# A change to a kernel

A Trainium2 kernel in Tile for eight cores. Each change is traced through the code before it is run; then its result is given, and at the end why.

## The inputs

From the reference program:

~~~python
D_MODEL = 2048
BATCH = 1
SEQ = 512
DEPTH = 1
POOL_WINDOWS = (2, 4, 8, 16)
POOL_GROUPS = 4
POOL_GROUP_DIM = D_MODEL // 16
POOL_WIDTH = POOL_GROUPS * POOL_GROUP_DIM
GDN_HEAD_DIM = 128
GDN_HEADS = (3 * D_MODEL // 8) // GDN_HEAD_DIM
GDN_WIDTH = GDN_HEADS * GDN_HEAD_DIM
GDN_CONV = 4
GDN_CHUNK = 64
LRU_BLOCK_DIM = 128
LRU_WIDTH = D_MODEL - POOL_WIDTH - GDN_WIDTH
LRU_BLOCKS = LRU_WIDTH // LRU_BLOCK_DIM
LRU_CONV = 4
LRU_C = 8.0
IN_SIZES = (POOL_WIDTH, GDN_WIDTH, GDN_WIDTH, GDN_WIDTH, GDN_WIDTH, GDN_HEADS, GDN_HEADS, LRU_WIDTH, LRU_WIDTH)
IN_COLS = POOL_WIDTH + 4 * GDN_WIDTH + 2 * GDN_HEADS + 2 * LRU_WIDTH
D_FF = 3 * D_MODEL
FFN_CONV = 3
EPS = 1e-6
kernel_name = 'hymba_pool_gdn_rglru_convffn'
~~~

The reference program's inputs, by name, type and shape, before any split over the cores:

~~~text
x: bfloat16 [1, 512, 2048]
norm1_w: bfloat16 [1, 2048]
w_in: bfloat16 [1, 2048, 5132]
pool_w: bfloat16 [1, 4, 128, 128]
pool_b: bfloat16 [1, 4, 128]
pool_scale: bfloat16 [1, 512]
gdn_conv_w: bfloat16 [1, 4, 2304]
gdn_a_log: bfloat16 [1, 6]
gdn_dt_bias: bfloat16 [1, 6]
gdn_norm_w: bfloat16 [1, 128]
lru_conv_w: bfloat16 [1, 4, 768]
lru_conv_b: bfloat16 [1, 768]
lru_wa: bfloat16 [1, 6, 128, 128]
lru_ba: bfloat16 [1, 768]
lru_wx: bfloat16 [1, 6, 128, 128]
lru_bx: bfloat16 [1, 768]
lru_lambda: bfloat16 [1, 768]
w_out: bfloat16 [1, 2048, 2048]
norm2_w: bfloat16 [1, 2048]
ffn_up: bfloat16 [1, 2048, 12288]
ffn_conv_w: bfloat16 [1, 3, 6144]
ffn_down: bfloat16 [1, 6144, 2048]
final_norm_w: bfloat16 [2048]
~~~

## The kernel

This version passes the check below. Parts that the changes do not touch are left out, as marked.

~~~python
import numpy as np
import ml_dtypes
from concourse import mybir
import concourse.bass as bass
from concourse.mybir import AluOpType as A, ActivationFunctionType as F
BF = mybir.dt.bfloat16
F32 = mybir.dt.float32
GROUPS = [list(range(8))]
ALL8 = ("core_a", "core_b", "hbm")
LEVELS = (1, 2, 4, 8, 16, 32, 64)
EPS = 1e-6
def input_shard_spec():
# ... lines 13 to 18 left out
def const_tables():
    p = np.arange(128)[:, None]
    q = np.arange(128)[None, :]
    ident = (p == q)
    cb1 = np.stack([ident, p <= q], 1).astype(ml_dtypes.bfloat16)
    masks = []
    for b in LEVELS:
        masks.append(((p // b) % 2 == 0) & (q // b == p // b + 1))
    for b in LEVELS[:-1]:
        masks.append(((q // b) % 2 == 0) & (p // b == q // b + 1))
    cb2 = np.stack(masks, 1).astype(ml_dtypes.bfloat16)
# ... lines 30 to 40 stand in the diff
        absel[h, h, 0] = 1
        absel[6 + h, h, 1] = 1
    band = np.zeros((8, 128, 3, 256))
    for c in range(8):
        w, base, t0 = (2, 4, 8, 16)[c % 4], 192 * (c // 4), 256 * (c // 4)
# ... lines 46 to 49 left out
    return dict(cb1=cb1, cb2=cb2, sel=sel.astype(ml_dtypes.bfloat16), m16=m16, absel=absel,
                band=band.astype(ml_dtypes.bfloat16))
def kernel(tc, ins, outs):
    nc = tc.nc
    out = outs[0][0]
    V, S, G, T = nc.vector, nc.scalar, nc.gpsimd, nc.tensor
    dma = nc.sync.dma_start
    tabs = {k: nc.inline_tensor(v, name="tab_" + k) for k, v in const_tables().items()}
    pid = nc.sync.partition_id()
    h6 = pid % 6
# ... lines 60 to 63 left out
    win = ins["w_in"][0].rearrange("(k p) f -> p k f", p=128)
    up = ins["ffn_up"][0].rearrange("(k p) f -> p k f", p=128)
# ... lines 66 to 69 left out
    ):
        cnt = [0]
        def bank(i, dtype=F32, shape=None):
            cnt[0] += 1
            if shape is None:
                shape = [128, 512] if dtype == F32 else [128, 1024]
            return pp.tile(shape, dtype, name="bk%d_%d" % (i, cnt[0]), tag="bank%d" % i)
        rot = [0]
        def mm(dtype=F32, shape=None):
            rot[0] = (rot[0] + 1) % 4
            return bank(rot[0], dtype, shape)
        kt = lambda shape, dtype, name: keep.tile(shape, dtype, name=name, tag=name)
        cb1 = kt([128, 2, 128], BF, "cb1")
        ident, trib = cb1[:, 0, :], cb1[:, 1, :]
        ones = kt([128, 128], BF, "ones")[:]
        onesf = kt([128, 128], F32, "onesf")[:]
        sel = kt([128, 4, 64], BF, "sel")
        m16 = kt([64, 64], F32, "m16")
        absel = kt([12, 2], F32, "absel")
# ... lines 89 to 94 left out
        PT = kt([128, 25], F32, "PT")
        y2_all = kt([128, 16, 512], BF, "y2_all")
        yl_all = y2_all[:, 0:8]
        yp_all = y2_all[:, 8:12].rearrange("p a f -> p (a f)").rearrange("p (r t) -> p r t", r=8)
        n2r = kt([2, 128], BF, "n2r")
        yg_all = kt([128, 8, 512], BF, "yg_all")
        x1_all = [kt([128, 8, 512], BF, "x1_all%d" % m) for m in range(2)]
        ss_all = kt([8, 512], F32, "ss_all")
        xr64 = kt([64, 8, 256], BF, "xr64")
        xo = kt([64, 8, 256], BF, "xo")
        wout = kt([128, 16, 256], BF, "wout")
        upw = [[kt([128, 16, 256], BF, "upw%d_%d" % (gv, i)) if i < 1 else None for i in range(3)] for gv in range(2)]
# ... lines 107 to 117 stand in the diff
        wb = {n: et([128, 16, 128], BF, "w_" + n) for n in ("q", "k", "v", "xr")}
        cb2 = et([128, 13, 128], BF, "cb2")
        band = et([128, 3, 256], BF, "band")
        poolw = et([128, 128], BF, "poolw")
# ... lines 122 to 127 left out
        xin = ins["x"][0]
        for h in range(2):
            dma(out=xt[64 * h:64 * h + 64, :], in_=xin[:, 1024 * h:1024 * h + 1024])
        S.dma_start(out=cb1[:], in_=tabs["cb1"][:, :, :])
        S.dma_start(out=n1r[:], in_=ins["norm1_w"][0].rearrange("(k p) -> k p", p=128))
        S.preload_act_table_set("natural_log_exp_and_others")
        c0 = 128 * h6
        dma(out=wab[:], in_=win[:, :, 3584:3596])
        dma(out=wb["k"][:], in_=win[:, :, bass.ds(1280 + 128 * h6, 128)])
        dma(out=prmA[0:12, :], in_=ins["gdn_conv_w"][0].rearrange("t (j h c) -> t j h c", j=3, c=128)[:, :, bass.ds(h6, 1), :].rearrange("t j a c -> (t j a) c"))
        dma(out=prmA[12:16, :], in_=ins["lru_conv_w"][0][:, bass.ds(c0, 128)])
        dma(out=absel[:], in_=tabs["absel"][:, bass.ds(h6, 1), :].rearrange("p a b -> p (a b)"))
        dma(out=alog[:, 0:1], in_=ins["gdn_a_log"][0:1, bass.ds(h6, 1)].partition_broadcast(128).rearrange("p a b -> p (a b)"))
        dma(out=alog[:, 1:2], in_=ins["gdn_dt_bias"][0:1, bass.ds(h6, 1)].partition_broadcast(128).rearrange("p a b -> p (a b)"))
        def load_up(gv, i, t):
            dma(out=t[:], in_=up[:, :, bass.ds(6144 * gv + 256 * i + 768 * pid, 256)])
        def load_w(name, src):
            wb[name] = et([128, 16, 128], BF, "w_" + name)
            dma(out=wb[name][:], in_=src)
        G.memset(onesf, 1.0)
        G.memset(ones, 1.0)
# ... lines 149 to 151 left out
        V.memset(eps_t[:, 2:3], float(np.log(0.5)))
        V.memset(eps_t[:, 3:4], float(np.log(128.0 ** -0.5)))
        eps1, one1, lnhalf, lnq, eps4 = (eps_t[:, i:i + 1] for i in range(5))
        cc_cm = tc.collective(
            replica_groups=GROUPS,
            shared_outs=[hT[0][:], hT[1][:], rs[:], ab_all[:], xo[:], yl_all, yp_all, yg_all[:], x1_all[0][:], x1_all[1][:], ss_all[:]],
# ... lines 158 to 160 left out
        def bcast(dst, src, **kw):
            s = next(sems)
            inc = cc.remote_dma_broadcast_einops(dst, src, remote_sem=s, **kw)
            cc.wait_inc(s, inc, acquire=[dst])
# ... lines 165 to 170 left out
        S.activation(sq[:], xt[:], F.Square, accum_out=ssx[:])
        V.tensor_tensor(fold[:], ident[:, 0:64], ident[:, 64:128], A.add)
        pst = [bank(6, BF), bank(4, BF)]
        pn = bank(5, BF)
        for b in range(8):
            T.transpose(pst[b // 4][:, 128 * (b % 4):128 * (b % 4) + 128], xt[:, 128 * b:128 * b + 128], ident)
            if b == 3:
                T.transpose(pn[:, 0:16], n1r[:], ident[0:16, 0:16])
# ... lines 179 to 183 left out
        for i in range(2):
            bcast(hT[i][:], hTm[i][:].rearrange("p b h r -> p (b h) r"), repeat="R p k f -> S p R k f")
        V.tensor_scalar(fss[:], fold[:], ssx[:], None, A.mult)
        pss0 = bank(5)
        T.matmul(pss0[:, 0:64], lhsT=onesf, rhs=fss[:], start=True, stop=True)
        S.activation(lrs[:], pss0[:, 0:64], F.Ln, scale=1.0 / 2048, bias=eps1)
        S.activation(rso[:], lrs[:], F.Exp, scale=-0.5)
        bcast(rs[:], rso[:], repeat="R p f -> S p R f")
        psab = bank(7)
        for k in range(16):
            T.matmul(psab[0:12, 0:64], lhsT=wab[:, k, :], rhs=hTm[(k % 8) // 4][:, k % 4, k // 8, :], start=(k == 0), stop=(k == 15))
        abm = et([12, 64], F32, "abm")
# ... lines 196 to 215 stand in the diff
        dg = et([128, 16, 128], BF, "dg")
        for j in (1, 0, 2):
            for t in range(4):
                V.tensor_scalar(dg[:, 4 * j + t, :], ident, PA[:, 3 * t + j:3 * t + j + 1], None, A.mult)
        for t in range(4):
            V.tensor_scalar(dg[:, 12 + t, :], ident, PA[:, 12 + t:13 + t], None, A.mult)
        col = lambda i: PT[:, i:i + 1]
        raw = {}
        for n in ("k", "q", "v", "xr"):
            raw[n] = et([128, 515], BF, "raw_" + n)
            G.memset(raw[n][:, 0:3], 0.0)
        pj = {}
        korder = [k for i in range(2) for k in range(16) if (k % 8) // 4 == i]
        def proj_part(n, a, b):
            if a == 0:
                pj[n] = mm()
            for i in range(a, b):
                k = korder[i]
                T.matmul(pj[n][:], lhsT=wb[n][:, k, :], rhs=hT[(k % 8) // 4][:, :, (k % 4) * 2 + k // 8, :], start=(i == 0), stop=(i == 15))
        def evac_raw(n):
            V.tensor_tensor(raw[n][:, 3:515], pj[n][:], rsf, A.mult)
        pcv_ = {}
        def conv4(name, j):
            p = mm()
            for t in range(4):
# ... lines 241 to 253 stand in the diff
            dma(out=wout[:], in_=ins["w_out"][0].rearrange("(k p) f -> p k f", p=128))
            dma(out=n2r[:], in_=ins["norm2_w"][0].rearrange("(k p) -> k p", p=128)[bass.ds(2 * pid, 2), :])
            dma(out=sel[:], in_=tabs["sel"][:, :, :])
# ... lines 257 to 281 stand in the diff
            for i in range(a, b):
                k = korder[i]
                T.matmul(pj["pool"][:, 0:320], lhsT=wb["pool"][:, k, :], rhs=hT[(k % 8) // 4][:, bass.ds(3 * thalf, 5), (k % 4) * 2 + k // 8, :],
                         start=(i == 0), stop=(i == 15))
# ... lines 286 to 293 stand in the diff
                units[ui[0]]()
                ui[0] += 1
        proj_part("k", 0, 12)
        gs = et([128, 20, 4], F32, "gs")
        gb = et([128, 3, 4], BF, "gb")
        gcol = lambda i: gs[:, i, :]
# ... lines 300 to 309 stand in the diff
        V.tensor_copy(al[:, 0:2], alog[:])
        S.activation(al[:, 2:3], al[:, 0:1], F.Exp)
        V.tensor_scalar(al[:, 3:4], al[:, 2:3], -1.0, None, A.mult)
        V.tensor_scalar(gcol(XA), pabv[:, :, 0], al[:, 1:2], None, A.add)
        V.tensor_scalar(gcol(NB), pabv[:, :, 1], -1.0, 80.0, A.mult, A.min)
        V.tensor_scalar(gcol(XN), gcol(XA), -1.0, None, A.mult)
        V.tensor_tensor(gcol(AB), gcol(XA), gcol(XN), A.max)
        S.activation(gcol(E1), gcol(AB), F.Exp, scale=-1.0)
        S.activation(gcol(EB), gcol(NB), F.Exp)
        S.activation(gcol(L1), gcol(E1), F.Ln, bias=one1)
        S.preload_act_table_set("silu_and_others")
        V.scalar_tensor_tensor(gcol(SPL), gcol(XA), 0.0, gcol(L1), A.max, A.add)
        V.tensor_scalar(gcol(GG), gcol(SPL), al[:, 3:4], None, A.mult)
        V.tensor_copy(gb[:, 0, :], gcol(GG))
        V.tensor_copy(gcol(GH), gb[:, 0, :])
        V.tensor_tensor(gb[:, 1, :], gcol(GG), gcol(GH), A.subtract)
# ... lines 326 to 333 stand in the diff
        for i in range(2):
            T.matmul(pg[:, 4:8], lhsT=ones, rhs=gb[:, i, :], start=(i == 0), stop=(i == 1))
        pgr = bank(6)
        for n in range(4):
            for i in range(2):
                T.matmul(pgr[:, 128 * n:128 * n + 128], lhsT=gb[:, i, n:n + 1].to_broadcast([128, 128]), rhs=trib, start=(i == 0), stop=(i == 1))
        pbr = bank(7)
# ... lines 341 to 346 stand in the diff
        def l2norm_a(n, src, bk):
            sqt = et([128, 512], BF, "sqt_" + n)
            V.tensor_tensor(sqt[:], src[:], src[:], A.mult)
            pss = bank(bk) if bk is not None else mm()
            T.matmul(pss[:], lhsT=ones, rhs=sqt[:], start=True, stop=True)
            return pss
        def l2norm_b(n, src, pss, eps, b=None):
            lnt = et([128, 512], F32, "lnt_" + n)
            S.activation(lnt[:], pss[:], F.Ln, bias=eps)
            rk = et([128, 512], BF, "rk_" + n)
            if b is None:
                S.activation(rk[:], lnt[:], F.Exp, scale=-0.5)
            else:
                S.activation(rk[:], lnt[:], F.Exp, scale=-0.5, bias=b)
# ... lines 361 to 367 stand in the diff
        for n in range(4):
            V.tensor_scalar(dla[:, n, :], pgr[:, 128 * n:128 * n + 128], gs[:, GC, n:n + 1], 0.0, A.subtract, A.max)
        for n in range(4):
            V.tensor_scalar(dua[:, n, :], pgr[:, 128 * n:128 * n + 128], gs[:, GC, n:n + 1], 0.0, A.subtract, A.min)
        DU = et([128, 4, 128], BF, "DU")
        DL = et([128, 4, 128], BF, "DL")
        DUb = et([128, 4, 128], BF, "DUb")
        DLb = et([128, 4, 128], BF, "DLb")
        DUi = et([128, 4, 128], BF, "DUi")
        eGr = et([128, 512], BF, "eGr")
# ... lines 378 to 396 stand in the diff
            LB[b] = et([128, 4, 128], BF, "LB%d" % b)
        U = et([128, 4, 128], BF, "U")
        L = et([128, 4, 128], BF, "L")
# ... lines 400 to 419 stand in the diff
        pkt = bank(7, BF)
        for n in range(4):
            c = slice(128 * n, 128 * n + 128)
            T.transpose(pkt[:, c], kT[:, c], ident)
        V.tensor_tensor(gcol(KDS), gcol(GL), gcol(GC), A.subtract)
        S.activation(gcol(EG), gcol(GC), F.Exp)
        S.activation(gcol(KDS), gcol(KDS), F.Exp)
        S.activation(gcol(EGL), gcol(GL), F.Exp)
        ktok = et([128, 4, 128], BF, "ktok")
        S.activation(ktok[:], pkt[:, 0:512].rearrange("p (n t) -> p n t", n=4), F.Copy)
        V.tensor_tensor(gcol(KBS), gcol(BE), gcol(EG), A.mult)
        V.tensor_scalar(gcol(VBS), gcol(BE), 0.5, None, A.mult)
        kv = et([128, 4, 256], BF, "kv")
        kd = et([128, 4, 128], BF, "kd")
        egI = et([128, 4, 128], BF, "egI")
        pb3 = lambda i: gs[:, i, :].unsqueeze(2).to_broadcast([128, 4, 128])
        def inv_level(b, f1, f2, act=()):
            last = b == 64
            rows = R[:].rearrange("p n (j two b) -> p n j two b", two=2, b=b)
            rowst = Rt[:].rearrange("p n (j two b) -> p n j two b", two=2, b=b)
            py = bank(4, F32)
            pyv = py[:, 0:256].rearrange("p (n j b) -> p n j b", n=4, b=b)
            for n in range(4):
                T.matmul(pyv[:, n], lhsT=LB[b][:, n, :], rhs=rows[:, n, :, 1, :], start=True, stop=True)
            y = et([128, 4, 64], BF, "y%d" % (LEVELS.index(b) % 2))
            S.activation(y[:].rearrange("p n f -> p (n f)"), py[:, 0:256], F.Copy)
            if not last:
                pz = bank(5, F32)
                pzv = pz[:, 0:256].rearrange("p (n j b) -> p n j b", n=4, b=b)
                for n in range(4):
                    T.matmul(pzv[:, n], lhsT=UB[b][:, n, :], rhs=rowst[:, n, :, 0, :], start=True, stop=True)
                z = et([128, 4, 64], BF, "z%d" % (LEVELS.index(b) % 2))
                V.tensor_copy(z[:].rearrange("p n f -> p (n f)"), pz[:, 0:256])
            fill(f1)
            p1 = bank(6, F32)
            for n in range(4):
                T.matmul(p1[:, 64 * n:64 * n + 64], lhsT=Rt[:, n, :], rhs=y[:, n, :], start=True, stop=True)
            if not last:
                p2 = bank(7, F32)
                for n in range(4):
                    T.matmul(p2[:, 64 * n:64 * n + 64], lhsT=R[:, n, :], rhs=z[:, n, :], start=True, stop=True)
            V.tensor_tensor(rows[:, :, :, 1, :], rows[:, :, :, 1, :],
                            p1[:, 0:256].rearrange("p (n j b) -> p n j b", n=4, b=b), A.subtract)
            if not last:
                V.tensor_tensor(rowst[:, :, :, 0, :], rowst[:, :, :, 0, :],
# ... lines 465 to 480 stand in the diff
        hb = et([128, 4], F32, "hb")
# ... lines 482 to 490 stand in the diff
        nth = et([128, 512], F32, "nth")
        S.activation(tr[:], pg2["r"][:], F.Tanh, scale=0.5, bias=hb[:, 0:1])
# ... lines 493 to 504 stand in the diff
        pvt = mm(BF)
        for n in range(4):
# ... lines 507 to 524 stand in the diff
            T.matmul(pw[n // 2][:, 256 * (n % 2):256 * (n % 2) + 256], lhsT=R[:, n, :], rhs=kv[:, n, :], start=True, stop=True)
        S.activation(wcu[:, 0:2, :], pw[0][:].rearrange("p (n t) -> p n t", n=2), F.Copy)
# ... lines 527 to 538 stand in the diff
            T.matmul(pA[:, 128 * n - 128:128 * n], lhsT=wc(n), rhs=kd[:, n, :], start=True, stop=True)
        V.tensor_tensor(AT[:], egI[:, 1:3, :], pA[:, 0:256].rearrange("p (n t) -> p n t", n=2), A.subtract)
        st_ps = [bank(7), bank(4), bank(7)]
        SS = et([128, 3, 128], BF, "SS")
        def state(n):
            T.matmul(st_ps[n][:, 0:128], lhsT=kd[:, n, :], rhs=uc(n), start=True, stop=(n == 0))
            if n:
# ... lines 546 to 596 stand in the diff
        V.tensor_scalar(zz[:], zz[:], col(0), None, A.mult)
        og = et([128, 512], BF, "ogt")
        V.tensor_tensor(og[:], po[:], zz[:], A.mult)
# ... lines 600 to 607 stand in the diff
        def out_lru(m):
            mc = slice(128 * m, 128 * m + 128)
            for j in range(6):
                T.matmul(po1[m][:], lhsT=wout[:, 10 + j, mc], rhs=yl_all[:, j, :], start=False, stop=False)
        def out_res(m):
            mc = slice(128 * m, 128 * m + 128)
            for r in range(8):
                T.matmul(po1[m][:, 64 * r:64 * r + 64], lhsT=xo[:, r, mc], rhs=ident[0:64, 0:64], start=(r == 0), stop=False)
# ... lines 616 to 620 left out
        pu = mm(BF)
        for n in range(3):
            w = 128 if n < 2 else 64
            T.transpose(pu[0:w, 128 * n:128 * n + 128], uT[:, 128 * n:128 * n + w], ident)
        u = et([128, 3, 128], BF, "u")
        V.tensor_copy(u[:, 0:2], pu[:, 0:256].rearrange("p (n c) -> p n c", n=2))
        V.tensor_copy(u[0:64, 2], pu[0:64, 256:384])
        out_res(1)
        pd = mm()
        for n in range(3):
# ... lines 631 to 642 stand in the diff
        x1q = et([128, 2, 512], BF, "x1q")
        n2col = et([128, 2], F32, "n2col")
        pn2 = bank(5, BF)
        T.transpose(pn2[:, 0:2], n2r[:], ident[0:2, 0:2])
        V.tensor_copy(n2col[:], pn2[:, 0:2])
        out_more(0, lambda j: yg_all[:, j, :], 4, 6, False)
        out_more(1, lambda j: yg_all[:, j, :], 4, 6, False)
        for m in range(2):
            out_more(m, lambda j: yp_all.rearrange("p (h g) t -> p g h t", h=2)[:, j], 0, 4, True)
            S.activation(x1s[m][:], po1[m][:], F.Copy, scale=n2col[:, m:m + 1])
            bcast(x1_all[m][:], x1s[m][:], repeat="R p f -> S p R f")
            V.tensor_copy(x1T[:, m, :], po1[m][:])
            V.tensor_tensor(x1q[:, m, :], x1T[:, m, :], x1T[:, m, :], A.mult)
        pq = bank(4)
        for m in range(2):
            T.matmul(pq[0:1, :], lhsT=ones[:, 0:1], rhs=x1q[:, m, :], start=(m == 0), stop=(m == 1))
        ssr = et([1, 512], F32, "ssr")
        V.tensor_copy(ssr[:], pq[0:1, :])
        bcast(ss_all[:], ssr[:], repeat="R p f -> S (R p) f")
# ... lines 662 to 665 left out
        lt = lambda shape, dtype, name: late.tile(shape, dtype, name=name, tag=name)
        down = lt([128, 6, 2048], BF, "down")
        for gv in range(2):
            for i in (1, 2):
                upw[gv][i] = lt([128, 16, 256], BF, "upw%d_%d" % (gv, i))
        y2f = y2_all[:].rearrange("p a f -> p (a f)")
        e3 = [y2f[:, 2048 * i:2048 * i + 2048] for i in range(4)]
        e4 = [lt([64, 8, 512], BF, "e4_%d" % i) for i in range(4)]
        fnw = lt([64, 512], BF, "fnw")
        V.tensor_copy(upw[0][1][0:1, 0, 0:1], x1T[0:1, 1, 0:1])
        for i in (1, 2):
# ... lines 677 to 697 stand in the diff
            for r in range(8):
                T.matmul(pf[f, gv][:], lhsT=upw[gv][f // 2][:, 2 * r + m, 128 * (f % 2):128 * (f % 2) + 128], rhs=x1_all[m][:, r, :],
                         start=(m == 0 and r == 0), stop=(m == 1 and r == 7))
        for f in range(6):
            for gv in range(2):
# ... lines 703 to 708 stand in the diff
        for f in range(6):
            pgv = [pf[f, 0], pf[f, 1]]
            gp = lt([128, 514], BF, "gp%d" % (f % 2))
            V.memset(gp[:, 0:2], 0.0)
            V.tensor_tensor(gp[:, 2:514], pgv[0][:], r2[:], A.mult)
            w3 = lambda t: col(7 + 6 * t + f)
            cv = lt([128, 512], BF, "cv%d" % (f % 2))
            V.tensor_scalar(cv[:], gp[:, 2:514], w3(2), None, A.mult)
# ... lines 717 to 729 stand in the diff
                if j == 0:
                    parts[t] = lt([128, 2048], BF, "part%d" % (t % 2))
                part = parts[t]
                p = bank(j)
# ... lines 734 to 736 left out
                if j % 2:
                    S.activation(part[:, 512 * j:512 * j + 512], p[:], F.Copy)
                else:
                    V.tensor_copy(part[:, 512 * j:512 * j + 512], p[:])
            def send(t):
                part = parts[t]
                own = part[:, bass.ds(vpid * 256, 256)]
                V.tensor_tensor(own, own, x1r[:, t, :], A.add)
                s = next(sems)
                inc = cc.remote_dma_broadcast_einops(e3[t], part[:], remote_sem=s, rearrange="R (S i) f -> S (R i) f")
                cc.wait_inc(s, inc, acquire=[e3[t]])
            def final_a(t):
                pf = fins[t] = bank(4 + 2 * (t % 2))
                for j in range(4):
                    T.matmul(pf[0:64, :], lhsT=sel[:, j, :], rhs=e3[t][:, 512 * j:512 * j + 512], start=(j == 0), stop=(j == 3))
                fs = lt([64, 4], F32, "fs%d" % t)
                fsq = lt([64, 512], BF, "fsq%d" % (t % 2))
                S.activation(fsq[:], pf[0:64, :], F.Square, accum_out=fs[:, 0:1])
                fins[t] = (pf, fs)
            def final_b(t):
                pf, fs = fins[t]
                pf2 = bank(5 + 2 * (t % 2))
                T.matmul(pf2[0:64, 0:1], lhsT=m16[:], rhs=fs[:, 0:1], start=True, stop=True)
                S.activation(fs[:, 1:2], pf2[0:64, 0:1], F.Ln, scale=1.0 / 2048, bias=eps_t[0:64, 0:1])
                S.activation(fs[:, 2:3], fs[:, 1:2], F.Exp, scale=-0.5)
                fo = lt([64, 512], BF, "fo%d" % t)
                V.scalar_tensor_tensor(fo[:], pf[0:64, :], fs[:, 2:3], fnw[:], A.mult, A.mult)
# ... lines 764 to 779 stand in the diff
~~~

## The check

Each version is built for the chip and then run in the instruction-level simulator with its race detector on. The run must end, and the outputs must be finite and agree with the reference within bounds. A version can fail by a data race, a semaphore race, a deadlock, NaN or inf, wrong values, a read of memory that it has not written, or a refusal by the build. The simulator fills memory that was never written with NaN and refuses most reads of bytes that still belong to an earlier tile. Tile gives a tile its slot at its first write; tiles of one tag take their slots in the order in which the code first writes them, while other ready work may be reordered; a deadlock over slots is found when the kernel is built.

## Change 1, to the kernel above

~~~diff
--- before.py
+++ after.py
@@ -30,11 +30,11 @@
     sel = np.zeros((128, 4, 64))
     for j in range(4):
         for k in range(128):
-            sel[k, j, 16 * j + k % 16] = 1
+            sel[k, j, 4 * (k % 16) + j] = 1
     m16 = np.zeros((128, 64), np.float32)
     for a in range(64):
         for b in range(64):
-            if a % 16 == b % 16:
+            if a // 4 == b // 4:
                 m16[a, b] = 1
     absel = np.zeros((12, 6, 2), np.float32)
     for h in range(6):
@@ -107,11 +107,12 @@
         x1T = kt([128, 2, 512], BF, "x1T")
         early_cm = tc.sbuf_pool(name="early", bufs=1, reuse_waits="tile")
         early = early_cm.__enter__()
-        shared = {"xt": "P0", "dua": "P0", "la": "P0", "ssr": "P0", "dla": "P1", "lnt_q": "P1",
+        shared = {"xt": "P0", "dua": "P0", "la": "P0", "ssr": "P0", "dla": "P1", "lnt_q": "P4",
                   "m2": "P1", "sq": "P2", "tr": "P2", "nth": "P3", "wab": "P3",
                   "lnm": "P4", "lno": "P4", "lnt_k": "P4", "bi": "P5", "x1q": "P5", "zl": "P5", "yp": "tq",
-                  "w_k": "W0", "w_gr": "W0", "w_q": "W1", "w_z": "W1", "w_xr": "W2", "w_pool": "W2",
-                  "sqt_q": "sqt_k", "rk_q": "rk_k", "uT": "s_k", "u": "sqt_k", "dT": "tv", "osq": "tz", "og": "zc_", "hh": "ti"}
+                  "w_k": "W0", "w_gr": "W0", "w_xr": "W1", "w_z": "W1", "w_q": "W2", "w_pool": "W2",
+                  "sqt_q": "sqt_k", "rk_q": "rk_k", "uT": "s_k", "u": "sqt_k", "dT": "tv", "osq": "LB8", "hh": "ti",
+                  "ro": "UB2", "gz": "UB4", "ogt": "UB8", "x1s0": "LB1", "x1s1": "LB2", "ggr": "UB16", "mh": "LB4"}
         et = lambda shape, dtype, name: early.tile(shape, dtype, name=name, tag=shared.get(name, name))
         xt = et([128, 1024], BF, "xt")
         wab = et([128, 16, 12], BF, "wab")
@@ -196,20 +197,19 @@
         V.tensor_tensor(abm[:], psab[0:12, 0:64], rso[0:12, :], A.mult)
         bcast(ab_all[:], abm[:], repeat="R p f -> S p R f")
         rsf = rs[:].rearrange("p r f -> p (r f)")
-        V.tensor_copy(wb["q"][0:1, 0, 0:1], abm[0:1, 0:1])
+        V.tensor_copy(wb["xr"][0:1, 0, 0:1], abm[0:1, 0:1])
+        dma(out=wb["xr"][:], in_=win[:, :, bass.ds(3596 + 128 * h6, 128)])
         dma(out=wb["q"][:], in_=win[:, :, bass.ds(512 + 128 * h6, 128)])
-        dma(out=cb2[:], in_=tabs["cb2"][:, :, :])
-        dma(out=wb["xr"][:], in_=win[:, :, bass.ds(3596 + 128 * h6, 128)])
         for r, nm in ((1, "lru_conv_b"), (2, "lru_ba"), (3, "lru_bx"), (4, "lru_lambda")):
             dma(out=prmB[r:r + 1, :], in_=ins[nm][0:1, bass.ds(c0, 128)])
         dma(out=prmB[0:1, :], in_=ins["gdn_norm_w"][0:1, :])
-        dma(out=wb["v"][:], in_=win[:, :, bass.ds(2048 + 128 * h6, 128)])
         dma(out=prmB[5:6, :], in_=ins["pool_b"][0][bass.ds(p4, 1), :])
         dma(out=prmB[6:7, :], in_=ins["pool_scale"][0:1, bass.ds(128 * p4, 128)])
         dma(out=prmB[7:25, :], in_=ins["ffn_conv_w"][0].rearrange("t (m c) -> (t m) c", c=128))
+        dma(out=cb2[:], in_=tabs["cb2"][:, :, :])
+        dma(out=wb["v"][:], in_=win[:, :, bass.ds(2048 + 128 * h6, 128)])
         dma(out=wawx[:, 0, :], in_=ins["lru_wa"][0][bass.ds(h6, 1)].rearrange("a p c -> (a p) c"))
         dma(out=wawx[:, 1, :], in_=ins["lru_wx"][0][bass.ds(h6, 1)].rearrange("a p c -> (a p) c"))
-        dma(out=xr64[:], in_=xin.rearrange("r (s f) -> r s f", s=8))
         pprm = bank(5, BF)
         T.transpose(pprm[:, 0:16], prmA[:], ident[0:16, 0:16])
         V.tensor_copy(PA[:], pprm[:, 0:16])
@@ -241,13 +241,12 @@
                 T.matmul(p[:], lhsT=dg[:, 4 * j + t, :], rhs=raw[name][:, t:t + 512], start=(t == 0), stop=(t == 3))
             pcv_[name] = p
         units = []
-        def add_proj(n, done):
-            for a in range(0, 16, 4):
-                units.append(lambda a=a: (proj_part(n, a, a + 4), done() if a == 12 else None))
-        add_proj("q", lambda: (evac_raw("q"), load_w("z", win[:, :, bass.ds(2816 + 128 * h6, 128)])))
-        units.append(lambda: conv4("q", 0))
         def xr_done():
             evac_raw("xr")
+            load_w("z", win[:, :, bass.ds(2816 + 128 * h6, 128)])
+            dma(out=xr64[:], in_=xin.rearrange("r (s f) -> r s f", s=8))
+        def q_done():
+            evac_raw("q")
             load_w("pool", win[:, :, bass.ds(128 * p4, 128)])
             dma(out=band[:], in_=tabs["band"][bass.ds(pid, 1)].rearrange("a p b c -> (a p) b c"))
             dma(out=poolw[:], in_=ins["pool_w"][0][bass.ds(p4, 1)].rearrange("a p c -> (a p) c"))
@@ -257,25 +256,27 @@
             dma(out=m16[:], in_=tabs["m16"][0:64, :])
             for gv in range(2):
                 load_up(gv, 0, upw[gv][0])
-        add_proj("xr", xr_done)
-        units.append(lambda: conv4("xr", 3))
         xc = et([128, 512], BF, "xc")
+        gr = et([128, 512], BF, "gr")
+        gw = et([128, 512], F32, "gw")
+        zz = et([128, 512], BF, "zz")
+        zc_ = et([128, 512], F32, "zc_")
+        uT = et([128, 320], BF, "uT")
         pg2 = {}
         def gates():
             for i, n in enumerate(("r", "i")):
                 pg2[n] = mm()
                 T.matmul(pg2[n][:], lhsT=wawx[:, i, :], rhs=xc[:], start=True, stop=True)
-        add_proj("v", lambda: evac_raw("v"))
-        units.append(lambda: conv4("v", 2))
-        gr = et([128, 512], BF, "gr")
-        zz = et([128, 512], BF, "zz")
-        zc_ = et([128, 512], F32, "zc_")
+        def gr_done():
+            V.tensor_tensor(gr[:], pj["gr"][:], rsf, A.mult)
+            c = 2.0 * float(np.sqrt(2.0 / np.pi))
+            G.tensor_tensor(gw[:], gr[:], gr[:], A.mult)
+            G.tensor_scalar(gw[:], gw[:], -0.044715 * c, -c, A.mult, A.add)
+            G.tensor_tensor(gw[:], gw[:], gr[:], A.mult)
+            G.tensor_scalar(gw[:], gw[:], 40.0, None, A.min)
         def z_done():
             V.tensor_tensor(zz[:], pj["z"][:], rsf, A.mult)
-            V.tensor_scalar(zc_[:], zz[:], -1.0, 80.0, A.mult, A.min)
-        add_proj("gr", lambda: V.tensor_tensor(gr[:], pj["gr"][:], rsf, A.mult))
-        add_proj("z", z_done)
-        uT = et([128, 320], BF, "uT")
+            V.tensor_scalar(zc_[:], zz[:], -1.0, 40.0, A.mult, A.min)
         def pool_part(a, b):
             if a == 0:
                 pj["pool"] = mm()
@@ -286,8 +287,12 @@
             if b == 16:
                 V.tensor_tensor(uT[:].rearrange("p (r f) -> p r f", r=5), pj["pool"][:, 0:320].rearrange("p (r f) -> p r f", r=5),
                                 rs[:, bass.ds(3 * vhalf, 5), :], A.mult)
-        for a in range(0, 16, 4):
-            units.append(lambda a=a: pool_part(a, a + 4))
+        U4 = lambda n, i, done=None: lambda: (proj_part(n, 4 * i, 4 * i + 4), done() if i == 3 else None)
+        units += [U4("xr", 0), U4("xr", 1), U4("xr", 2), U4("xr", 3, xr_done), U4("q", 0), lambda: conv4("xr", 3)]
+        units += [U4("q", 1), U4("q", 2), U4("q", 3, q_done), U4("v", 0), lambda: conv4("q", 0), U4("v", 1), U4("v", 2)]
+        units += [U4("v", 3, lambda: evac_raw("v")), U4("gr", 0), lambda: conv4("v", 2), U4("gr", 1), U4("gr", 2), U4("gr", 3, gr_done)]
+        units += [U4("z", 0), U4("z", 1), U4("z", 2), U4("z", 3, z_done)]
+        units += [lambda a=a: pool_part(a, a + 4) for a in range(0, 16, 4)]
         ui = [0]
         def fill(n):
             for _ in range(n):
@@ -300,10 +305,10 @@
         pab = bank(4)
         abf = ab_all[:].rearrange("p r f -> p (r f)")
         pabv = pab[:, 0:8].rearrange("p (n c) -> p n c", c=2)
+        for n in range(4):
+            T.matmul(pabv[:, n, :], lhsT=abf[:, 128 * n:128 * n + 128], rhs=absel[:], start=True, stop=True)
         proj_part("k", 12, 16)
         evac_raw("k")
-        for n in range(4):
-            T.matmul(pabv[:, n, :], lhsT=abf[:, 128 * n:128 * n + 128], rhs=absel[:], start=True, stop=True)
         load_w("gr", win[:, :, bass.ds(4364 + 128 * h6, 128)])
         al = et([128, 4], F32, "al")
         XA, XN, AB, E1, L1, SPL, GG, GC, GL, NB, EB, BE, EG, KBS, KDS, EGL, VBS, GH = range(18)
@@ -326,8 +331,6 @@
         V.tensor_scalar(gcol(EB), gcol(EB), 1.0, None, A.add)
         V.reciprocal(gcol(BE), gcol(EB))
         V.tensor_copy(gb[:, 2, :], gcol(BE))
-        conv4("k", 1)
-        fill(2)
         pg = bank(5)
         for i in range(2):
             T.matmul(pg[:, 0:4], lhsT=trib, rhs=gb[:, i, :], start=(i == 0), stop=(i == 1))
@@ -341,6 +344,8 @@
         for n in range(4):
             T.matmul(pbr[:, 128 * n:128 * n + 128], lhsT=gb[:, 2, n:n + 1].to_broadcast([128, 128]), rhs=ident, start=True, stop=True)
         V.tensor_copy(gs[:, GC:GC + 2, :], pg[:, 0:8].rearrange("p (a b) -> p a b", a=2))
+        conv4("k", 1)
+        fill(1)
         sk = et([128, 512], BF, "s_k")
         S.activation(sk[:], pcv_["k"][:], F.Silu)
         S.preload_act_table_set("natural_log_exp_and_others")
@@ -361,7 +366,6 @@
             o = et([128, 512], BF, "n_" + n)
             V.tensor_tensor(o[:], src[:], rk[:], A.mult)
             return o
-        fill(1)
         pssk = l2norm_a("k", sk, 4)
         dua = et([128, 4, 128], F32, "dua")
         dla = et([128, 4, 128], F32, "dla")
@@ -378,19 +382,18 @@
         bc4 = lambda m: m.unsqueeze(1).to_broadcast([128, 4, 128])
         kT = l2norm_b("k", sk, pssk, eps1)
         S.activation(DL[:], dla[:], F.Exp, scale=-1.0)
-        S.activation(DU[:], dua[:], F.Exp)
+        fill(2)
         for n in range(4):
             V.tensor_scalar(DLb[:, n, :], DL[:, n, :], gs[:, BE, n:n + 1], None, A.mult)
-        V.tensor_tensor(DUb[:], DU[:], pbr[:].rearrange("p (n t) -> p n t", n=4), A.mult)
-        G.tensor_tensor(DUi[:], DU[:], bc4(trib), A.mult)
-        fill(2)
-        S.activation(eGr[:], pgr[:], F.Exp)
         pkk = bank(5)
         for n in range(4):
             c = slice(128 * n, 128 * n + 128)
             T.matmul(pkk[:, c], lhsT=kT[:, c], rhs=kT[:, c], start=True, stop=True)
         kkb = et([128, 4, 128], BF, "kkb")
         S.activation(kkb[:], pkk[:].rearrange("p (n t) -> p n t", n=4), F.Copy)
+        S.activation(DU[:], dua[:], F.Exp)
+        V.tensor_tensor(DUb[:], DU[:], pbr[:].rearrange("p (n t) -> p n t", n=4), A.mult)
+        S.activation(eGr[:], pgr[:], F.Exp)
         UB, LB = {}, {}
         for b in LEVELS[:-1]:
             UB[b] = et([128, 4, 128], BF, "UB%d" % b)
@@ -400,20 +403,25 @@
         R = et([128, 4, 128], BF, "R")
         Rt = et([128, 4, 128], BF, "Rt")
         LB[64] = L
-        def blocks(e, b):
-            i = LEVELS.index(b)
-            e.tensor_tensor(LB[b][:], L[:], bc4(cb2[:, 7 + i, :]), A.mult)
-            e.tensor_tensor(UB[b][:], U[:], bc4(cb2[:, i, :]), A.mult)
+        def lblock(e, b):
+            e.tensor_tensor(LB[b][:], L[:], bc4(cb2[:, 7 + LEVELS.index(b), :]), A.mult)
+        def ublock(e, b):
+            e.tensor_tensor(UB[b][:], U[:], bc4(cb2[:, LEVELS.index(b), :]), A.mult)
         V.tensor_tensor(L[:], kkb[:], DLb[:], A.mult)
         V.tensor_tensor(U[:], kkb[:], DUb[:], A.mult)
-        blocks(V, 1)
+        ublock(V, 1)
         V.tensor_tensor(R[:], bc4(ident), UB[1][:], A.subtract)
+        lblock(V, 2)
+        lblock(V, 1)
         V.tensor_tensor(Rt[:], bc4(ident), LB[1][:], A.subtract)
-        blocks(V, 2)
-        blocks(G, 4)
-        blocks(G, 8)
-        blocks(V, 16)
-        blocks(V, 32)
+        ublock(V, 2)
+        for b in (4, 8):
+            lblock(G, b)
+            ublock(G, b)
+        G.tensor_tensor(DUi[:], DU[:], bc4(trib), A.mult)
+        for b in (16, 32):
+            lblock(V, b)
+            ublock(V, b)
         V.memset(L[0:64, :, :], 0.0)
         V.memset(L[64:128, :, 64:128], 0.0)
         fill(2)
@@ -465,16 +473,7 @@
                                 p2[:, 0:256].rearrange("p (n j b) -> p n j b", n=4, b=b), A.subtract)
             fill(f2)
         tq, q2, tv, v2 = (et([128, 512], BF, n) for n in ("tq", "q2", "tv", "v2"))
-        fill(1)
-        inv_level(2, 1, 1)
-        S.preload_act_table_set("gelu_apprx_tanh_and_others")
-        S.activation(tq[:], pcv_["q"][:], F.Tanh, scale=0.5)
-        V.scalar_tensor_tensor(q2[:], tq[:], 1.0, pcv_["q"][:], A.add, A.mult)
-        G.tensor_tensor(kv[:, :, 0:128], ktok[:], pb3(KBS), A.mult)
-        G.tensor_tensor(kd[:], ktok[:], pb3(KDS), A.mult)
-        for n in range(1, 3):
-            G.tensor_scalar(egI[:, n, :], ident, gs[:, EGL, n:n + 1], None, A.mult)
-        pprm2 = mm(BF)
+        pprm2 = bank(4, BF)
         T.transpose(pprm2[:, 0:25], prmB[:], ident[0:25, 0:25])
         V.tensor_copy(PT[:], pprm2[:, 0:25])
         lp = et([128, 8], F32, "lp")
@@ -482,9 +481,20 @@
         V.tensor_scalar(lp[:, 0:1], col(4), -1.0, None, A.mult)
         V.tensor_tensor(lp[:, 1:2], lp[:, 0:1], col(4), A.max)
         V.tensor_scalar(hb[:, 0:2], PT[:, 2:4], 0.5, None, A.mult)
+        S.activation(lp[:, 2:3], lp[:, 1:2], F.Exp, scale=-1.0)
+        S.activation(lp[:, 3:4], lp[:, 2:3], F.Ln, bias=one1)
+        V.scalar_tensor_tensor(lp[:, 4:5], lp[:, 0:1], 0.0, lp[:, 3:4], A.max, A.add)
+        V.tensor_scalar(lp[:, 5:6], lp[:, 4:5], -4.0, None, A.mult)
+        V.tensor_scalar(lp[:, 6:7], lp[:, 4:5], 4.0, None, A.mult)
+        fill(1)
+        inv_level(2, 1, 1)
+        S.preload_act_table_set("gelu_apprx_tanh_and_others")
+        S.activation(xc[:], pcv_["xr"][:], F.Identity, bias=col(1))
+        G.tensor_tensor(kv[:, :, 0:128], ktok[:], pb3(KBS), A.mult)
+        G.tensor_tensor(kd[:], ktok[:], pb3(KDS), A.mult)
+        for n in range(1, 3):
+            G.tensor_scalar(egI[:, n, :], ident, gs[:, EGL, n:n + 1], None, A.mult)
         inv_level(4, 1, 1)
-        S.activation(xc[:], pcv_["xr"][:], F.Identity, bias=col(1))
-        inv_level(8, 1, 1)
         gates()
         tr = et([128, 512], F32, "tr")
         ti = et([128, 512], BF, "ti")
@@ -493,12 +503,22 @@
         S.activation(ti[:], pg2["i"][:], F.Tanh, scale=0.5, bias=hb[:, 1:2])
         ixc = et([128, 512], BF, "ixc")
         V.scalar_tensor_tensor(ixc[:], ti[:], 1.0, xc[:], A.add, A.mult)
-        inv_level(16, 1, 1)
+        inv_level(8, 2, 1)
+        S.activation(nth[:], tr[:], F.Tanh, scale=lp[:, 6:7], bias=lp[:, 6:7])
+        S.activation(tq[:], pcv_["q"][:], F.Tanh, scale=0.5)
+        V.scalar_tensor_tensor(q2[:], tq[:], 1.0, pcv_["q"][:], A.add, A.mult)
+        inv_level(16, 2, 1)
         S.activation(tv[:], pcv_["v"][:], F.Tanh, scale=0.5)
         V.scalar_tensor_tensor(v2[:], tv[:], 1.0, pcv_["v"][:], A.add, A.mult)
         S.preload_act_table_set("natural_log_exp_and_others")
+        la = et([128, 512], F32, "la")
         pssq = l2norm_a("q", q2, None)
-        inv_level(32, 1, 1)
+        inv_level(32, 2, 1)
+        S.activation(la[:], tr[:], F.Exp, scale=lp[:, 5:6], bias=lp[:, 5:6])
+        m2 = et([128, 512], F32, "m2")
+        V.tensor_tensor(m2[:], la[:], la[:], A.mult)
+        V.scalar_tensor_tensor(m2[:], m2[:], 1.0, nth[:], A.add, A.mult)
+        V.tensor_scalar(m2[:], m2[:], 1e-18, None, A.max)
         qT = l2norm_b("q", q2, pssq, eps4, lnq)
         qd = et([128, 512], BF, "qd")
         G.tensor_tensor(qd[:], qT[:], eGr[:], A.mult)
@@ -507,18 +527,16 @@
             c = slice(128 * n, 128 * n + 128)
             T.transpose(pvt[:, c], v2[:, c], ident)
         V.tensor_tensor(kv[:, :, 128:256], pvt[:, 0:512].rearrange("p (n t) -> p n t", n=4), pb3(VBS), A.mult)
-        S.activation(lp[:, 2:3], lp[:, 1:2], F.Exp, scale=-1.0)
-        S.activation(lp[:, 3:4], lp[:, 2:3], F.Ln, bias=one1)
-        V.scalar_tensor_tensor(lp[:, 4:5], lp[:, 0:1], 0.0, lp[:, 3:4], A.max, A.add)
-        V.tensor_scalar(lp[:, 5:6], lp[:, 4:5], -4.0, None, A.mult)
-        V.tensor_scalar(lp[:, 6:7], lp[:, 4:5], 4.0, None, A.mult)
-        inv_level(64, 1, 1)
+        inv_level(64, 2, 2)
         pat = mm()
         for n in range(4):
             c = slice(128 * n, 128 * n + 128)
             T.matmul(pat[:, c], lhsT=kT[:, c], rhs=qT[:, c], start=True, stop=True)
         att = et([128, 4, 128], BF, "att")
         V.tensor_tensor(att[:], pat[:].rearrange("p (n t) -> p n t", n=4), DUi[:], A.mult)
+        mh = et([128, 512], BF, "mh")
+        lnm = et([128, 512], F32, "lnm")
+        S.activation(lnm[:], m2[:], F.Ln)
         pw = [bank(4), bank(5)]
         wcu = et([128, 4, 256], BF, "wcu")
         for n in range(4):
@@ -527,12 +545,10 @@
         V.tensor_copy(wcu[:, 2:4, :], pw[1][:].rearrange("p (n t) -> p n t", n=2))
         wc = lambda n: wcu[:, n, 0:128]
         uc = lambda n: wcu[:, n, 128:256]
-        la = et([128, 512], F32, "la")
-        S.activation(la[:], tr[:], F.Exp, scale=lp[:, 5:6], bias=lp[:, 5:6])
-        S.preload_act_table_set("gelu_apprx_tanh_and_others")
-        S.activation(nth[:], tr[:], F.Tanh, scale=lp[:, 6:7], bias=lp[:, 6:7])
-        ggr = et([128, 512], BF, "ggr")
-        fill(1)
+        S.activation(mh[:], lnm[:], F.Exp, scale=0.5, bias=lnhalf)
+        V.memset(mh[:, 0:1], 0.5)
+        bi = et([128, 512], F32, "bi")
+        G.tensor_tensor(bi[:], mh[:], ixc[:], A.mult)
         pA = bank(6)
         AT = et([128, 2, 128], BF, "AT")
         for n in (1, 2):
@@ -546,51 +562,42 @@
                 T.matmul(st_ps[n][:, 0:128], lhsT=AT[:, n - 1, :], rhs=SS[:, n - 1, :], start=False, stop=True)
             S.activation(SS[:, n, :], st_ps[n][:, 0:128], F.Copy)
         state(0)
-        S.activation(ggr[:], gr[:], F.Gelu_apprx_tanh)
         pQ = bank(5)
         for n in range(1, 4):
             T.matmul(pQ[:, 128 * n - 128:128 * n], lhsT=wc(n), rhs=att[:, n, :], start=True, stop=True)
         Qe = et([128, 3, 128], BF, "Qe")
         V.tensor_tensor(Qe[:], qd[:, 128:512].rearrange("p (n t) -> p n t", n=3), pQ[:, 0:384].rearrange("p (n t) -> p n t", n=3), A.subtract)
+        S.activation(gw[:], gw[:], F.Exp)
+        state(1)
         fill(1)
-        state(1)
-        S.preload_act_table_set("natural_log_exp_and_others")
-        fill(1)
+        S.activation(gw[:], gw[:], F.Ln, bias=one1)
         state(2)
-        m2 = et([128, 512], F32, "m2")
-        V.tensor_tensor(m2[:], la[:], la[:], A.mult)
-        V.scalar_tensor_tensor(m2[:], m2[:], 1.0, nth[:], A.add, A.mult)
-        V.tensor_scalar(m2[:], m2[:], 1e-18, None, A.max)
-        fill(1)
+        ggr = et([128, 512], BF, "ggr")
+        S.activation(ggr[:], gw[:], F.Exp, scale=-1.0)
         po = bank(6)
         for n in range(4):
             c = slice(128 * n, 128 * n + 128)
             T.matmul(po[:, c], lhsT=uc(n), rhs=att[:, n, :], start=True, stop=(n == 0))
             if n:
                 T.matmul(po[:, c], lhsT=SS[:, n - 1, :], rhs=Qe[:, n - 1, :], start=False, stop=True)
-        mh = et([128, 512], BF, "mh")
-        lnm = et([128, 512], F32, "lnm")
-        S.activation(lnm[:], m2[:], F.Ln)
-        S.activation(mh[:], lnm[:], F.Exp, scale=0.5, bias=lnhalf)
-        V.memset(mh[:, 0:1], 0.5)
         osq = et([128, 512], BF, "osq")
         S.activation(osq[:], po[:], F.Square)
-        bi = et([128, 512], F32, "bi")
-        G.tensor_tensor(bi[:], mh[:], ixc[:], A.mult)
-        hh = et([128, 512], BF, "hh")
-        V.tensor_tensor_scan(hh[:], la[:], bi[:], 0.0, A.mult, A.add)
-        yl = et([128, 512], BF, "yl")
-        V.tensor_tensor(yl[:], hh[:], ggr[:], A.mult)
-        bcast(xo[:], xr64[:], rearrange="R p S f -> S p R f")
         fill(1)
         pon = bank(5)
         T.matmul(pon[:], lhsT=ones, rhs=osq[:], start=True, stop=True)
+        hh = et([128, 512], BF, "hh")
+        V.tensor_tensor_scan(hh[:], la[:], bi[:], 0.0, A.mult, A.add)
+        V.tensor_tensor(gr[:], gr[:], ggr[:], A.mult)
+        yl = et([128, 512], BF, "yl")
+        V.tensor_tensor(yl[:], hh[:], gr[:], A.mult)
+        bcast(xo[:], xr64[:], rearrange="R p S f -> S p R f")
+        bcast(yl_all, yl[:], repeat="R p f -> S p R f")
         ze = et([128, 512], F32, "zl")
         gz = et([128, 512], BF, "gz")
+        lno = et([128, 512], F32, "lno")
+        ro = et([128, 512], BF, "ro")
         S.activation(zc_[:], zc_[:], F.Exp)
         S.activation(ze[:], zc_[:], F.Ln, bias=one1)
-        lno = et([128, 512], F32, "lno")
-        ro = et([128, 512], BF, "ro")
         S.activation(lno[:], pon[:], F.Ln, scale=1.0 / 128, bias=eps1)
         S.activation(ro[:], lno[:], F.Exp, scale=-0.5)
         S.activation(gz[:], ze[:], F.Exp, scale=-1.0)
@@ -600,8 +607,6 @@
         V.tensor_tensor(og[:], og[:], ro[:], A.mult)
         yg = et([128, 512], BF, "yg")
         V.tensor_tensor(yg[:], og[:], gz[:], A.mult)
-        bcast(yl_all, yl[:], repeat="R p f -> S p R f")
-        bcast(yg_all[:], yg[:], repeat="R p f -> S p R f")
         fill(2)
         assert ui[0] == len(units), (ui[0], len(units))
         po1 = [bank(6), bank(7)]
@@ -631,12 +636,13 @@
             w = 128 if n < 2 else 64
             T.matmul(pd[:, 0:256], lhsT=u[0:w, n, :], rhs=band[0:w, n, :], start=(n == 0), stop=(n == 2))
         dT = et([128, 256], BF, "dT")
-        S.activation(dT[:], pd[:, 0:256], F.Copy)
+        V.tensor_copy(dT[:], pd[:, 0:256])
         out_lru(0)
         py_ = mm()
         T.matmul(py_[:, 0:256], lhsT=poolw[:], rhs=dT[:], start=True, stop=True)
         yp = et([128, 256], BF, "yp")
         V.tensor_scalar(yp[:], py_[:, 0:256], col(5), col(6), A.add, A.mult)
+        bcast(yg_all[:], yg[:], repeat="R p f -> S p R f")
         bcast(yp_all, yp[:], repeat="R p f -> S p R f")
         out_lru(1)
         x1s = [et([128, 512], BF, "x1s%d" % m) for m in range(2)]
@@ -677,21 +683,8 @@
             for gv in range(2):
                 load_up(gv, i, upw[gv][i])
         dma(out=down[:], in_=ins["ffn_down"][0].rearrange("(k p) f -> p k f", p=128))
-        for j in range(4):
-            dma(out=fnw[16 * j:16 * j + 16, :], in_=ins["final_norm_w"][512 * j:512 * j + 512].partition_broadcast(16))
-        pr2 = bank(7)
-        T.matmul(pr2[:], lhsT=onesf[0:8, :], rhs=ss_all[:], start=True, stop=True)
-        lr2 = lt([128, 512], F32, "lr2")
-        r2 = lt([128, 512], BF, "r2")
-        S.activation(lr2[:], pr2[:], F.Ln, scale=1.0 / 2048, bias=eps1)
-        S.activation(r2[:], lr2[:], F.Exp, scale=-0.5)
-        x1r = lt([128, 4, 256], BF, "x1r")
-        px = bank(5, BF)
-        for i in range(4):
-            for m in range(2):
-                T.transpose(px[:, 256 * i + 128 * m:256 * i + 128 * m + 128], x1T[:, m, 128 * i:128 * i + 128], ident)
-        V.tensor_copy(x1r[:].rearrange("p i c -> p (i c)"), px[:])
-        S.preload_act_table_set("gelu_apprx_tanh_and_others")
+        for i in range(16):
+            dma(out=fnw[4 * i:4 * i + 4, :], in_=ins["final_norm_w"].rearrange("(j f) -> j f", j=4))
         act = [lt([128, 512], BF, "act%d" % f) for f in range(6)]
         pf = {}
         def up_mm(f, gv, m):
@@ -703,6 +696,19 @@
                 pf[f, gv] = bank(4 * ((f // 2) % 2) + 2 * (f % 2) + gv)
             if f == 0:
                 continue
+            if f == 2:
+                pr2 = bank(6)
+                T.matmul(pr2[:], lhsT=onesf[0:8, :], rhs=ss_all[:], start=True, stop=True)
+                lr2 = lt([128, 512], F32, "lr2")
+                r2 = lt([128, 512], BF, "r2")
+                S.activation(lr2[:], pr2[:], F.Ln, scale=1.0 / 2048, bias=eps1)
+                S.activation(r2[:], lr2[:], F.Exp, scale=-0.5)
+                x1r = lt([128, 4, 256], BF, "x1r")
+                px = bank(7, BF)
+                for i in range(4):
+                    for m in range(2):
+                        T.transpose(px[:, 256 * i + 128 * m:256 * i + 128 * m + 128], x1T[:, m, 128 * i:128 * i + 128], ident)
+                V.tensor_copy(x1r[:].rearrange("p i c -> p (i c)"), px[:])
             todo = [(0, g, v, m) for m in range(2) for g in range(2) for v in range(2)] if f == 1 else [(f, f, v, m) for v in range(2) for m in range(2)]
             for _, g, v, m in todo:
                 up_mm(g, v, m)
@@ -717,13 +723,15 @@
             V.scalar_tensor_tensor(cv[:], gp[:, 1:513], w3(1), cv[:], A.mult, A.add)
             V.scalar_tensor_tensor(cv[:], gp[:, 0:512], w3(0), cv[:], A.mult, A.add)
             gl = lt([128, 512], BF, "gl%d" % (f % 2))
+            if f == 0:
+                S.preload_act_table_set("gelu_apprx_tanh_and_others")
             S.activation(gl[:], cv[:], F.Gelu_apprx_tanh)
             vv = lt([128, 512], BF, "vv%d" % (f % 2))
             V.tensor_tensor(vv[:], pgv[1][:], r2[:], A.mult)
             V.tensor_tensor(act[f][:], vv[:], gl[:], A.mult)
         with tc.collective(replica_groups=GROUPS, shared_outs=e3 + [t[:] for t in e4], sems=8) as cc:
             sems = iter(cc.sems)
-            outv = out.rearrange("(t R i) (j f) -> t j i R f", t=4, R=8, j=4)
+            outv = out.rearrange("(t R i) (j f) -> t (i j) R f", t=4, R=8, j=4)
             S.preload_act_table_set("natural_log_exp_and_others")
             parts, fins = {}, {}
             def down_mm(t, j):
@@ -764,16 +772,15 @@
                 s = next(sems)
                 inc = cc.remote_dma_broadcast_einops(e4[t][:], fo[:], remote_sem=s, repeat="R p f -> S p R f")
                 cc.wait_inc(s, inc, acquire=[e4[t][:]])
-                for j in range(4):
-                    dma(out=outv[t, j], in_=e4[t][16 * j:16 * j + 16, :, :])
+                dma(out=outv[t], in_=e4[t][:])
             for t in range(4):
                 for j in range(4):
                     down_mm(t, j)
                     if t and j == 2:
                         final_a(t - 1)
-                    if t and j == 3:
-                        final_b(t - 1)
                 send(t)
+                if t:
+                    final_b(t - 1)
             final_a(3)
             final_b(3)
         late_cm.__exit__(None, None, None)
~~~

### Trace

1. Hunks in order.
 - `sel`, `m16`: output row of a token/column pair becomes `4*i+j`.
 - `shared`: new tag aliases on LB*/UB*; `lnt_q` to P4; `w_q` to W2; `w_xr` to W1.
 - Weight and parameter DMAs reordered; the gating copy now writes `wb["xr"]`.
 - `units` rebuilt; `gw` added; `pab` matmuls and `conv4("k")` moved.
 - DU/DUb/DUi/eGr and the block masks reordered.
 - `pprm2` on bank 4; `lp`, `nth`, `la`, `m2`, `lnm`, `mh`, `bi` moved earlier.
 - GELU of `gr` computed from Exp/Ln; bcast order becomes xo, yl, yg, yp.
 - `pr2`, `px` move into the f == 2 trip on banks 6, 7; `fnw`, `outv` and `final_b` change.

2. Does the unit count still meet `assert ui[0] == len(units)`? Units: 6 + 7 + 6 + 4 + 4 = 27. Fills: 1 (after conv k), 2 (after DL), 2 (after the memsets of L), 1 before inv_level(2), then 2, 2, 3, 3, 3, 4 inside the levels, then 1, 1, 2. The sum is 27, so the assert holds.

3. Does a rotating PSUM bank get written before its old reader in program order? `mm` gives 1, 2, 3, 0 and so on.
 - k 1; conv k 2; xr 3; q 0; conv xr 1 (k evacuated).
 - v at the second fill of inv_level(4): bank 2, after `sk` read conv k.
 - gates: 3 (xr evacuated) and 0 (`q_done` ran in the first fill of level 4).
 - conv q, first fill of level 8: bank 1; `xc` read it before level 4.
 - gr in level 16: bank 2, after v's evacuation in the unit before. conv v: 3, after `tr`. `pssq`: 0, after `ti`.
 - `pvt`: 1, after `q2`. z in level 64: 2, after `gr_done` in level 32. `pat`: 3, after `v2`. pool: 0, after `lnt_q`.
 - `pu` 1 after kv, `pd` 2 after `z_done`, `py_` 3 after `att`.
 Every reader precedes the new writer, so no slot cycle forms here.

4. Does each value exist where it is read? conv xr is unit 6, the fill just before inv_level(2); `xc` follows that level. conv q runs in level 8 and `tq` follows. conv v is the last fill of level 16 and `tv` follows. `gr` and `gw` finish in level 32, long before `S.activation(gw[:], gw[:], F.Exp)`. `lp[:, 6:7]` is written before inv_level(2), ahead of `nth`; `la` reads `lp[:, 5:6]`, also ready. All producers come first.

5. Weight slots. `load_w("z")` takes W1 inside `xr_done`, after all 16 xr matmuls; `load_w("pool")` takes W2 inside `q_done`; gr takes W0 after k. The first write of `w_xr` is the gating `tensor_copy`, with its DMA after; `w_q` is first written by its own DMA. On the sync queue z waits for the xr matmuls and pool for the q matmuls, whose weights are issued earlier. No DMA waits on something behind it.

6. New aliases, in first-write order.
 - P0: xt, dua, la, ssr. dua is last read by `DU`; la by the scan.
 - P1: dla, m2. P4: lnt_k, lnt_q, lnm, lno; each is read before the next write (`qT` before `lnm`, `mh` before `lno`).
 - P5: bi, zl, x1q. The scan reading bi stands before the `ze` write.
 - LB1/LB2 hold x1s*, LB4 mh, LB8 osq, UB2 ro, UB4 gz, UB8 ogt, UB16 ggr: all after the inverse level that reads the old tile. Each is 1024 bytes both ways.
 - `uT` is created before `s_k` but written only at pool 16, after `sk` is done, and a slot is taken at first write.
 Space: `gw` adds 2048 bytes, while several tags of 1024 bytes vanish, so SBUF use falls.

7. Block order: could L be zeroed before G reads it? `lblock(G, 4)` and `lblock(G, 8)` are written before `V.memset(L[0:64...`, so Tile tracks the write after read. `ublock(V,1)` precedes R, `lblock(V,1)` precedes Rt, and `DUi` is read only at `att`. `U` needs `DUb`, now computed just after kkb. These orders stand.

8. Explicit banks. `pprm2` takes bank 4 after `pssk` was read by `lnt_k`, and V copies it before `py` needs bank 4. pbr (7) is read by DUb before `pkt` writes; pgr (6) by eGr before `p1`. `pg` (5) is read by the `gs` copy before `pkk`. Tile makes these orders into semaphores.

9. The GELU arithmetic. With c = 2·sqrt(2/π): gw = x·(−0.044715·c·x² − c), which is −2u. Exp, Ln with bias 1, and Exp of the negative give sigmoid(2u); times gr that is tanh-GELU. The clip of 40 makes exp about 2e17, finite in fp32. `gr` is overwritten after `gw` has read it, and `yl = hh * gr`. All G operands are in SBUF, which respects the Trainium skill's rule in its PSUM page that GpSimd cannot touch PSUM. Values agree up to rounding.

10. Activation sets: Tanh for nth, tq and tv falls between the gelu preload and the natural_log_exp preload; la, lnm, mh, gw and ze come after the latter. `lp`'s Exp and Ln precede the gelu preload. In the FFN, r2's Exp is coded before the gelu preload at f == 0 of the second loop.

11. Broadcast order. yl is sent before yg, and yg is now before yp; all cores run the same order, and each takes the next entry of `sems`. `out_lru(0)` reads yl_all, sent earlier; `yg_all` is first read in `out_more`, after its bcast. `xr64` is loaded in `xr_done`, ahead of its bcast. The body of `cc.wait_inc` is not printed, but the count of sends is unchanged.

12. FFN banks. pf: f=0 0,1; f=1 2,3; f=2 4,5; f=3 6,7; f=4 0,1. At f=2, `pr2` (6) and `px` (7) precede f=3. Could f=4 on bank 0 deadlock? It waits for V to read pf[0], which needs r2, whose matmul sits on PE at f=2, earlier. So no cycle. px fills 1024 bf16, one 2 KiB bank.

13. The final layout. pf row 4i+j sums `e3[R*16+i, 512j+f]` over R. `m16` sums rows with equal a//4: the four j of one token. `fnw[4i:4i+4]` gets the four column blocks j. `outv` row (i j) has strides 2048 and 512 with j = 4, so 4·512 = 2048 merges into one step of 512 over 64 rows, and token t·128+16R+i matches. The shape [64, 8, 512] equals e4. No place still uses the old order.

14. `final_b(t-1)` after `send(t)`: does a cross-core cycle arise? send(t) needs down_mm(t) only, and the part slot from t−2 is freed by send(t−2). Semaphore use is send 0, send 1, fin 0, send 2, fin 1, send 3, fin 2, fin 3: eight, the same on every core, each used once.

15. Weighing: no fault appeared. The riskiest new accesses are the merged `(i j)` store, closed by strides 2048 = 4·512, and the LB/UB aliases, closed by the level order before them. The version should pass; the residual doubt is the unprinted collective machinery.

Verdict before the run: it passes the check (chance of passing: 87 in 100).

### Result

The version passed the check.

## Why change 1 passed

A near version deadlocked:

~~~text
concourse.bass_interp.DeadlockException: Deadlock detected!
Tile lnt_q_730 (needed by I-731, InstActivation from kernel.py::360) is waiting for a slot of tag 'P1' of pool 'early' (bufs=1); all of that tag's slots are held by m2_726.
If the tiles on a line above must be live at the same time, raise bufs= for their tag or give some of them another tag.
Core 0, ins I-733, InstActivation from kernel.py::365 deadlocked waiting for instruction I-731, InstActivation from kernel.py::360 to complete in instruction I-733
Core 0, ins I-735, InstTensorTensor from kernel.py::367 deadlocked waiting for instruction I-733, InstActivation from kernel.py::365 to complete in instruction I-735
[cut]
~~~

From that version to this one:

~~~diff
--- before.py
+++ after.py
@@ -108,5 +108,5 @@
         early_cm = tc.sbuf_pool(name="early", bufs=1, reuse_waits="tile")
         early = early_cm.__enter__()
-        shared = {"xt": "P0", "dua": "P0", "la": "P0", "ssr": "P0", "dla": "P1", "lnt_q": "P1",
+        shared = {"xt": "P0", "dua": "P0", "la": "P0", "ssr": "P0", "dla": "P1", "lnt_q": "P4",
                   "m2": "P1", "sq": "P2", "tr": "P2", "nth": "P3", "wab": "P3",
                   "lnm": "P4", "lno": "P4", "lnt_k": "P4", "bi": "P5", "x1q": "P5", "zl": "P5", "yp": "tq",
@@ -274,8 +274,8 @@
             G.tensor_scalar(gw[:], gw[:], -0.044715 * c, -c, A.mult, A.add)
             G.tensor_tensor(gw[:], gw[:], gr[:], A.mult)
-            G.tensor_scalar(gw[:], gw[:], 80.0, None, A.min)
+            G.tensor_scalar(gw[:], gw[:], 40.0, None, A.min)
         def z_done():
             V.tensor_tensor(zz[:], pj["z"][:], rsf, A.mult)
-            V.tensor_scalar(zc_[:], zz[:], -1.0, 80.0, A.mult, A.min)
+            V.tensor_scalar(zc_[:], zz[:], -1.0, 40.0, A.mult, A.min)
         def pool_part(a, b):
             if a == 0:
~~~

`lnt_q` could most easily have broken. The code first writes `m2` after `inv_level(32, 2, 1)`, then calls `l2norm_b("q", q2, pssq, eps4, lnq)`, which writes `lnt_q`. The last reader of `m2`, `S.activation(lnm[:], m2[:], F.Ln)`, comes only after `inv_level(64, 2, 2)`. So `m2` is live across `lnt_q`, and with `bufs=1` they cannot share a tag while the `lnm` activation stands behind the write of `lnt_q` on ScalarE.

The near version mapped `"lnt_q": "P1"` beside `"m2": "P1"`. Its message names the pair: `lnt_q_730`, needed by I-731, waits for a slot of `'P1'` held by `m2_726`. I-733 and I-735 are then `rk_q` and the product `n_q`, each stuck behind the one before. The closing edge is cut: likely the `lnm` activation stands behind I-731 on ScalarE.

Here the line is `"lnt_q": "P4"`. The tag is written in the order `lnt_k`, `lnt_q`, `lnm`, `lno`, and each tile's reader precedes the next write: `rk_k` frees it for `lnt_q`, `rk_q` for `lnm`, `mh` for `lno`. The rule of one live tile per slot is stated by the message; the order comes from the code.

On a chip. No chip run of this version is shown, and a pass in the simulator leaves that open.

The trace in hindsight. Step 6 decided it: it lists "P1: dla, m2" and "P4: lnt_k, lnt_q, lnm, lno" with a reader before each next write, though step 15 names other accesses as riskiest.

Step 14 is false in "send(t) needs down_mm(t) only": its add also reads `x1r[:, t, :]`, and `final_a(t - 1)` is coded before `down_mm(t, 3)`, so PE order can hold it for the peers' earlier send. No cycle follows, since send(t−1) never needs send(t).

Step 1's "bcast order becomes xo, yl, yg, yp" and step 11's "yg is now before yp" name no change: the old code already sent in that order, and only the places of the sends moved.

Step 6 is false for `LB1` in "all after the inverse level that reads the old tile": no level with b = 1 is called. Its reader is the subtraction that writes `Rt`, which is coded long before `x1s0`, so the alias still holds.

The recounts hold: 27 units and 27 fills, eight semaphores in the last collective, 64 rows of stride 512. Step 11 rested on the unprinted `wait_inc`; the pass settles that doubt in the simulator.

To carry over. When a change moves a tile's first write earlier, list every tile of its single-slot tag in write order, and check that the old tile's last reader is coded before the next tile's first write, or does not wait behind that write.
